# Moving the attention-norm mean and scale from the attnT bank into the output bank, with earlier release of the attnT bank

A Trainium2 kernel in raw Bass, reviewed for correctness before it was run.

## The reference

~~~python
import jax, jax.numpy as jnp
from jax import lax
import numpy as np
D_MODEL = 1024
BATCH = 1
SEQ = 512
DEPTH = 1
D_PLE = 256
N_ATTN_HEADS = 8
HEAD_DIM = 64
D_ATTN = N_ATTN_HEADS * HEAD_DIM
N_GMLP_GROUPS = 8
GMLP_GROUP_DIM = 64
D_GMLP = N_GMLP_GROUPS * GMLP_GROUP_DIM
D_MIX = D_ATTN + D_GMLP
D_IN_PROJ = 3 * D_ATTN + 2 * D_GMLP
D_FF = 4 * D_MODEL
MOBA_BLOCK = 256
MOBA_TOPK = 3
Q_CHUNK = 128
GMLP_CHUNK = 128
ROPE_THETA = 500000.0
ROPE_DIM = HEAD_DIM // 4
NORM_EPS = 1e-6
NEG_INF = -1e30
kernel_name = "hymba_moba_gmlp_hybrid_layer"
def rms_norm(x, g):
    xf = x.astype(jnp.float32)
    y = xf * lax.rsqrt(jnp.mean(xf * xf, axis=-1, keepdims=True) + NORM_EPS)
    return (y * g.astype(jnp.float32)).astype(x.dtype)
def layer_norm(x, g, b):
    xf = x.astype(jnp.float32)
    mu = jnp.mean(xf, axis=-1, keepdims=True)
    xc = xf - mu
    var = jnp.mean(xc * xc, axis=-1, keepdims=True)
    y = xc * lax.rsqrt(var + NORM_EPS) * g.astype(jnp.float32) + b.astype(jnp.float32)
    return y.astype(x.dtype)
def partial_rope(x, pos):
    half = ROPE_DIM // 2
    inv_freq = ROPE_THETA ** (-jnp.arange(half, dtype=jnp.float32) / half)
    ang = pos.astype(jnp.float32)[:, None] * inv_freq[None, :]
    cos = jnp.cos(ang)[None, :, None, :]
    sin = jnp.sin(ang)[None, :, None, :]
    xr = x[..., :ROPE_DIM].astype(jnp.float32)
    x1, x2 = xr[..., :half], xr[..., half:]
    rot = jnp.concatenate([x1 * cos - x2 * sin, x2 * cos + x1 * sin], axis=-1)
    return jnp.concatenate([rot.astype(x.dtype), x[..., ROPE_DIM:]], axis=-1)
def moba_attention(q, k, v):
    B, S, H, Dh = q.shape
    nb = -(-S // MOBA_BLOCK)
    pad = nb * MOBA_BLOCK - S
    k_p = jnp.pad(k, ((0, 0), (0, pad), (0, 0), (0, 0)))
    v_p = jnp.pad(v, ((0, 0), (0, pad), (0, 0), (0, 0)))
    k_blk = k_p.reshape(B, nb, MOBA_BLOCK, H, Dh).transpose(0, 3, 1, 2, 4)
    v_blk = v_p.reshape(B, nb, MOBA_BLOCK, H, Dh).transpose(0, 3, 1, 2, 4)
    k_mean = jnp.mean(k_blk.astype(jnp.float32), axis=3)
    pos = jnp.arange(S)
    own_blk = pos // MOBA_BLOCK
    gate = jnp.einsum('bshd,bhnd->bhsn', q.astype(jnp.float32), k_mean)
    past = jnp.arange(nb)[None, :] < own_blk[:, None]
    gate = jnp.where(past[None, None], gate, NEG_INF)
    topk = min(MOBA_TOPK, nb)
    _, sel = lax.top_k(gate, topk)
    sel_valid = sel < own_blk[:, None]
    scale = HEAD_DIM ** -0.5
    n_qc = S // Q_CHUNK
    qs = q * scale
    q_c = qs.reshape(B, n_qc, Q_CHUNK, H, Dh).transpose(0, 1, 3, 2, 4).reshape(B * n_qc, H, Q_CHUNK, Dh)
    sel_c = sel.reshape(B, H, n_qc, Q_CHUNK, topk).transpose(0, 2, 1, 3, 4).reshape(B * n_qc, H, Q_CHUNK, topk)
    val_c = sel_valid.reshape(B, H, n_qc, Q_CHUNK, topk).transpose(0, 2, 1, 3, 4).reshape(B * n_qc, H, Q_CHUNK, topk)
    b_idx = jnp.repeat(jnp.arange(B, dtype=jnp.int32), n_qc)
    c_idx = jnp.tile(jnp.arange(n_qc, dtype=jnp.int32), B)
    h_ix = jnp.arange(H)[:, None, None]
    n_sel = topk * MOBA_BLOCK
    def query_block(args):
        b, c, qc, selc, validc = args
        kb = k_blk[b]
        vb = v_blk[b]
        k_sel = kb[h_ix, selc]
        v_sel = vb[h_ix, selc]
        s_sel = jnp.einsum('hqd,hqnld->hqnl', qc, k_sel).astype(jnp.float32)
        s_sel = jnp.where(validc[..., None], s_sel, NEG_INF).reshape(H, Q_CHUNK, n_sel)
        i = (c * Q_CHUNK) // MOBA_BLOCK
        k_own = kb[:, i]
        v_own = vb[:, i]
        q_pos = c * Q_CHUNK + jnp.arange(Q_CHUNK)
        k_pos = i * MOBA_BLOCK + jnp.arange(MOBA_BLOCK)
        s_own = jnp.einsum('hqd,hld->hql', qc, k_own).astype(jnp.float32)
        s_own = jnp.where(k_pos[None, None, :] <= q_pos[None, :, None], s_own, NEG_INF)
        probs = jax.nn.softmax(jnp.concatenate([s_sel, s_own], axis=-1), axis=-1).astype(v.dtype)
        p_sel = probs[..., :n_sel].reshape(H, Q_CHUNK, topk, MOBA_BLOCK)
        p_own = probs[..., n_sel:]
        return (jnp.einsum('hqnl,hqnld->hqd', p_sel, v_sel)
                + jnp.einsum('hql,hld->hqd', p_own, v_own))
    o = lax.map(query_block, (b_idx, c_idx, q_c, sel_c, val_c))
    return o.reshape(B, n_qc, H, Q_CHUNK, Dh).transpose(0, 1, 3, 2, 4).reshape(B, S, H * Dh)
def gmlp_spatial_gating(u, gv, ln_g, ln_b, w_s, b_s):
    B, S, _ = gv.shape
    vn = layer_norm(gv, ln_g, ln_b)
    nc = S // GMLP_CHUNK
    vc = vn.reshape(B, nc, GMLP_CHUNK, N_GMLP_GROUPS, GMLP_GROUP_DIM)
    causal = jnp.tril(jnp.ones((GMLP_CHUNK, GMLP_CHUNK), dtype=bool))
    w = jnp.where(causal[None], w_s, 0.0)
    mixed = jnp.einsum('gts,bcsgd->bctgd', w, vc) + b_s.T[None, None, :, :, None]
    return u * mixed.reshape(B, S, D_GMLP)
def setup_inputs(seed: int = 0) -> dict:
    key = jax.random.key(seed)
    ks = jax.random.split(key, 20)
    f32 = jnp.float32
    def nrm(k, shape, scale):
        return jax.random.normal(k, shape, f32) * scale
    def gain(k, shape):
        return 1.0 + 0.05 * jax.random.normal(k, shape, f32)
    return {
        "x": jax.random.normal(ks[0], (BATCH, SEQ, D_MODEL), f32),
        "p": jax.random.normal(ks[1], (DEPTH, BATCH, SEQ, D_PLE), f32),
        "mix_pre_g": gain(ks[2], (DEPTH, D_MODEL)),
        "w_in": nrm(ks[3], (DEPTH, D_MODEL, D_IN_PROJ), D_MODEL ** -0.5),
        "gmlp_ln_g": gain(ks[4], (DEPTH, D_GMLP)),
        "gmlp_ln_b": nrm(ks[5], (DEPTH, D_GMLP), 0.02),
        "w_s": nrm(ks[6], (DEPTH, N_GMLP_GROUPS, GMLP_CHUNK, GMLP_CHUNK), GMLP_CHUNK ** -0.5),
        "b_s": 1.0 + 0.1 * jax.random.normal(ks[7], (DEPTH, N_GMLP_GROUPS, GMLP_CHUNK), f32),
        "attn_out_g": gain(ks[8], (DEPTH, D_ATTN)),
        "gmlp_out_g": gain(ks[9], (DEPTH, D_GMLP)),
        "w_o": nrm(ks[10], (DEPTH, D_MIX, D_MODEL), D_MIX ** -0.5),
        "mix_post_g": gain(ks[11], (DEPTH, D_MODEL)),
        "mlp_pre_g": gain(ks[12], (DEPTH, D_MODEL)),
        "w_up": nrm(ks[13], (DEPTH, D_MODEL, D_FF), D_MODEL ** -0.5),
        "w_down": nrm(ks[14], (DEPTH, D_FF, D_MODEL), D_FF ** -0.5),
        "mlp_post_g": gain(ks[15], (DEPTH, D_MODEL)),
        "w_ple": nrm(ks[16], (DEPTH, D_PLE, D_MODEL), D_PLE ** -0.5),
        "w_ple_gate": nrm(ks[17], (DEPTH, D_MODEL, D_MODEL), D_MODEL ** -0.5),
        "b_ple_gate": nrm(ks[18], (DEPTH, D_MODEL), 0.02),
        "ple_post_g": gain(ks[19], (DEPTH, D_MODEL)),
    }
def reference(x, p, mix_pre_g, w_in, gmlp_ln_g, gmlp_ln_b, w_s, b_s, attn_out_g,
              gmlp_out_g, w_o, mix_post_g, mlp_pre_g, w_up, w_down, mlp_post_g,
              w_ple, w_ple_gate, b_ple_gate, ple_post_g):
    B, S, _ = x.shape
    pos = jnp.arange(S, dtype=jnp.int32)
    h = x
    for i in range(DEPTH):
        hn = rms_norm(h, mix_pre_g[i])
        proj = jnp.einsum('bsd,de->bse', hn, w_in[i])
        q, k, v, u, gv = jnp.split(
            proj, [D_ATTN, 2 * D_ATTN, 3 * D_ATTN, 3 * D_ATTN + D_GMLP], axis=-1)
        q = partial_rope(q.reshape(B, S, N_ATTN_HEADS, HEAD_DIM), pos)
        k = partial_rope(k.reshape(B, S, N_ATTN_HEADS, HEAD_DIM), pos)
        v = v.reshape(B, S, N_ATTN_HEADS, HEAD_DIM)
        attn_out = moba_attention(q, k, v)
        gmlp_out = gmlp_spatial_gating(jax.nn.gelu(u, approximate=False),
                                       jax.nn.gelu(gv, approximate=False),
                                       gmlp_ln_g[i], gmlp_ln_b[i], w_s[i], b_s[i])
        mixed = jnp.concatenate([rms_norm(attn_out, attn_out_g[i]),
                                 rms_norm(gmlp_out, gmlp_out_g[i])], axis=-1)
        h = h + rms_norm(jnp.einsum('bse,ed->bsd', mixed, w_o[i]), mix_post_g[i])
        hn = rms_norm(h, mlp_pre_g[i])
        ff = jnp.square(jax.nn.relu(jnp.einsum('bsd,df->bsf', hn, w_up[i])))
        h = h + rms_norm(jnp.einsum('bsf,fd->bsd', ff, w_down[i]), mlp_post_g[i])
        gate = jax.nn.sigmoid(jnp.einsum('bsd,de->bse', h, w_ple_gate[i]) + b_ple_gate[i])
        ple = jnp.einsum('bsp,pd->bsd', p[i], w_ple[i]) * gate
        h = h + rms_norm(ple, ple_post_g[i])
    return h
_drawn_inputs = setup_inputs
def setup_inputs(seed=0):
    import zlib
    import numpy as np
    out = dict(_drawn_inputs(seed))
    spreads = {}
    factors = {}
    for name, (base, spread) in spreads.items():
        noise = np.random.default_rng([zlib.crc32(name.encode()), seed]).standard_normal(out[name].shape)
        drawn = base * np.exp(spread * noise) if base else spread * noise
        out[name] = __import__('jax').numpy.asarray(drawn.astype(out[name].dtype))
    for name, factor in factors.items():
        out[name] = (out[name] * factor).astype(out[name].dtype)
    return out
~~~

## The kernel before

This version passed the check below.

Parts that the change does not touch are left out, as marked.

~~~python
from contextlib import ExitStack
import concourse.bass as bass
from concourse import mybir
F32 = mybir.dt.float32
F32R = mybir.dt.float32r
BF16 = mybir.dt.bfloat16
ALU = mybir.AluOpType
ACT = mybir.ActivationFunctionType
AXIS_X = mybir.AxisListType.X
P = 128
D = 1024
SEQ = 512
TT = SEQ // P
KD = D // P
W = 512
HALVES = D // W
HEADS, DH = 8, 64
PAIRS = HEADS // 2
GROUPS, GD = 8, 64
D_PLE = 256
KP = D_PLE // P
D_FF = 4 * D
CHUNKS = D_FF // D
HALF_ROPE = DH // 4 // 2
EPS = 1e-6
NEG = -1e30
KIB = 1024
SCALE = DH ** -0.5
G_GV, G_U, G_Q, G_K, G_V, G_O0, G_O1, G_PLE, G_FF = range(9)
SLAB_PLE = 7 * KD
SLAB_UP = SLAB_PLE + HALVES * KP
STEPS = D_FF // W
LAST = STEPS - 1
SLAB_GATE = SLAB_UP + STEPS * KD
PAIRS_OF_SLABS = (SLAB_GATE + HALVES * KD) // 2
FIRST_PAIRS = KD // 2
UP_SLOTS = 12
PRODUCTS = 7
BANK_CHAIN, BANK_E, BANK_12, BANK_UP = 0, 2, 4, 6
BANK_OF_PRODUCT = (BANK_CHAIN, BANK_E, BANK_CHAIN, BANK_CHAIN, BANK_CHAIN, BANK_12, BANK_E)
BEGINS_BANK = (True, True, False, False, False, True, False)
T_RING, A_RING = 3, 4
def pair_in_stream(pair):
    first_up, first_gate = SLAB_UP // 2, SLAB_GATE // 2
    if pair < first_up:
# ... lines 46 to 52 left out
WARM_UP_MATMULS = 42
BANK_S, BANK_PT, BANK_O = 3, 5, 7
# ... lines 55 to 89 left out
X_PIECES = ((0, range(0, 4)), (1, range(0, 4)), (0, range(4, 8)), (1, range(4, 8)),
            (2, range(KD)), (3, range(KD)))
FIRST_ORDER = ("x0", 0, 1, 2, "x1", 3, "x2", 4, 5, "x3", 6, 7, "x4", "x5")
GATE_TILES = ((0, 0, W), (1, 0, W), (0, W, W), (1, W, W), (2, 0, W), (2, W, W), (3, 0, W),
# ... lines 94 to 96 left out
STEP_TILES = [(17, 0), (17, 4), (18, 0), (18, 4), (19, 0), (19, 4), (20, 0), (20, 4),
              (21, 0), (21, 4), (22, 0), (22, 4), (23, 0), (23, 4), (24, 0), (24, 4)]
STEP_SPLITS = {0: [G_O0 * KD + 2], 1: [G_O0 * KD + 4], 2: [G_O0 * KD + 6], 5: [G_O1 * KD],
               6: [G_O1 * KD + 2], 7: [G_O1 * KD + 4], 8: [G_O1 * KD + 6]}
def hymba_layer(nc, x, xT, pT, weights, columns, rope, ws, rows, out):
# ... lines 102 to 104 left out
    FILLED_FF = len(phase1)
    filled2 = {name: FILLED_FF + i + 1 for i, name in enumerate(tail)}
    with ExitStack() as ctx:
        top = [0]
        def place(name, shape, dt=F32, at=None):
            size = 2 if dt == BF16 else 4
            for n in shape[1:]:
# ... lines 112 to 180 left out
        ple_spill = nc.dram_tensor("ple_spill", (P, TT, D), F32, kind="Internal").ap()
        def ple_of(t):
            return ple_late[t // 2][:, t % 2, :]
        psum = ctx.enter_context(nc.psum_tensor("psum", [P, 8, W], F32))
# ... lines 185 to 204 left out
        def sem(name):
            return ctx.enter_context(nc.semaphore(name))
# ... lines 207 to 229 left out
        rinv_ready, inverse_drained, attn_ready, at_squared, at_summed, mean_filled, mean_ready = (
            sem("rinv_ready"), sem("inverse_drained"), sem("attn_ready"), sem("at_squared"), sem("at_summed"),
            sem("mean_filled"), sem("mean_ready"))
        at_rstd, at_spread, scale_filled, at_scaled = (sem("at_rstd"), sem("at_spread"), sem("scale_filled"),
                                                       sem("at_scaled"))
        o_squared, o_rstd, o_normed = sem("o_squared"), sem("o_rstd"), sem("o_normed")
        h1_squared, h1_rstd, hn_ready = sem("h1_squared"), sem("h1_rstd"), sem("hn_ready")
# ... lines 237 to 262 left out
        def gain_of(slab):
# ... lines 264 to 267 left out
            if SLAB_UP <= slab < SLAB_GATE:
                return mlp_pre((slab - SLAB_UP) % KD)
            return None
        def raw_place(slab):
            if slab < KD:
                return first_raw[slab // 4][:, slab % 4, :]
            return raw[:, slab % 4, :]
        drained = {}
        def a_block(step, half, rows):
            return f[step % 2][:, 2 * rows:2 * rows + 2, half * (W // 2):(half + 1) * (W // 2)]
# ... lines 278 to 286 left out
        FIRST_LAST = PRODUCTS * LAST
# ... lines 288 to 301 left out
        def _(dve):
            count = [0]
            def drained_by_dve(instruction, name):
                instruction.then_inc(dve_drained, 1)
                count[0] += 1
                drained[name] = (dve_drained, count[0])
            def split_lo(gain, source, place_at):
                high = w_hi[:, place_at, :].bitcast(F32)
                if gain is None:
                    nc.vector.tensor_tensor(w_lo[:, place_at, :], source, high, ALU.subtract
                                            ).then_inc(slab_lo, 1)
# ... lines 313 to 352 left out
            def mix_drain(i):
                bank = psum[:, bank1["mix", i], :]
                dve.wait_ge(filled, filled1["mix", i])
                if i == 0:
# ... lines 357 to 364 left out
            def qkT_lo(i):
                cut = slice(i % TT * P, (i % TT + 1) * P)
                high, low = ((qT_hi, qT_lo), (kT_hi, kT_lo))[i // TT]
                if i == TT:
                    dve.wait_ge(xT_lo_done, len(X_PIECES))
                turn_lo(("qkT", i), low[:, :, cut], high[:, :, cut], bank1["qkT", i])
            def gate_turn_lo(t):
                cut = slice(t * P, (t + 1) * P)
                turn_lo(("gateT", t), mixT_lo[:, 0:4, cut], mixT_hi[:, 0:4, cut], bank1["gateT", t])
            for n in range(16):
                if n:
# ... lines 376 to 385 left out
                if n == 11:
                    dve.wait_ge(gm_rstd, 1)
                    for t in range(TT):
                        nc.vector.tensor_scalar(u[:, t, :], u[:, t, :], rstd_gm[:, t:t + 1], None,
                                                ALU.mult).then_inc(gm_scaled, 1)
                if 12 <= n <= 15:
# ... lines 392 to 394 left out
            def row_maxima(unit):
                n = (unit // PAIRS + 1) * P
                dve.wait_ge(scores_ready, unit + 1)
                diagonal = psum[:, BANK_S:BANK_S + 2, n - P:n]
                nc.vector.tensor_tensor(diagonal, diagonal, causal[:, None, :].to_broadcast([P, 2, P]),
                                        ALU.add).then_inc(scores_masked, 1)
                dve.wait_ge(scores_masked, unit + 1)
                if unit >= 1:
                    dve.wait_ge(probs_ready, unit)
                nc.vector.tensor_reduce(row_max, psum[:, BANK_S:BANK_S + 2, 0:n], AXIS_X, ALU.max
                                        ).then_inc(max_found, 1)
                dve.wait_ge(max_found, unit + 1)
                nc.vector.tensor_scalar(neg_max, row_max, -SCALE, None, ALU.mult).then_inc(max_ready, 1)
            def drain_pt0(unit):
                n = (unit // PAIRS + 1) * P
                dve.wait_ge(pt_filled, 2 * unit + 1)
                nc.vector.tensor_copy(probsT[:, 0].rearrange("p k q -> p (k q)")[:, 0:n],
                                      psum[:, BANK_PT, 0:n]).then_inc(pt0_drained, 1)
            def attn_inverse(qt):
                dve.wait_ge(probs_ready, PAIRS * (qt + 1))
                sums = rowsum[:, PAIRS * qt:PAIRS * (qt + 1), :].rearrange("p a b -> p (a b)")
                nc.vector.reciprocal(attn[:].rearrange("p (h d) -> p h d", d=DH),
                                     sums[:, :, None].to_broadcast([P, HEADS, DH])).then_inc(rinv_ready, 1)
            def attn_columns(qt):
                dve.wait_ge(pv_done, PAIRS * (qt + 1))
                dve.wait_ge(inverse_drained, qt + 1)
                nc.vector.tensor_tensor(attn[:], psum[:, BANK_O, :], attn[:], ALU.mult).then_inc(attn_ready, 1)
            def attn_sum(qt):
                dve.wait_ge(at_squared, qt + 1)
                nc.vector.tensor_reduce(at_rows[:], junk[:, W:2 * W].rearrange("p (a q) -> p q a", a=PAIRS),
                                        AXIS_X, ALU.add).then_inc(at_summed, 1)
            def attn_mean(qt):
                dve.wait_ge(mean_filled, qt + 1)
                nc.vector.tensor_scalar(mean_at[:, qt:qt + 1], psum[:, bank1["attnT", qt], 0:1], EPS, None,
                                        ALU.add).then_inc(mean_ready, 1)
            def attn_spread(qt):
                dve.wait_ge(at_rstd, qt + 1)
                nc.vector.tensor_copy(at_rows[:], rstd_at[:, qt:qt + 1].to_broadcast([P, P])).then_inc(at_spread, 1)
            def attn_scale(qt):
                dve.wait_ge(scale_filled, qt + 1)
                by_pair = attn[:].rearrange("p (a q) -> p a q", a=PAIRS)
                scale = psum[:, bank1["attnT", qt], P:2 * P]
                nc.vector.tensor_tensor(by_pair, by_pair, scale[:, None, :].to_broadcast([P, PAIRS, P]),
                                        ALU.mult).then_inc(at_scaled, 1)
                drained["attnT", qt] = (at_scaled, qt + 1)
            def attn_lo(qt):
                cut = slice(qt * P, (qt + 1) * P)
                turned[0] += 1
                dve.wait_ge(turned_hi, turned[0])
                drained_by_dve(nc.vector.tensor_tensor(
                    mixT_lo[:, 4:8, cut], attn[:].rearrange("p (a q) -> p a q", a=PAIRS),
                    mixT_hi[:, 4:8, cut].bitcast(F32), ALU.subtract), ("attn_lo", qt))
            def add_mixed(t):
                if t == 0:
                    dve.wait_ge(post_loaded, 16)
                dve.wait_ge(o_rstd, t + 1)
                for half in range(HALVES):
                    n = 20 + 2 * t + half
                    bank = psum[:, bank1["proj", n], :]
                    cut = slice(half * W, (half + 1) * W)
                    nc.vector.scalar_tensor_tensor(out=bank, in0=bank, scalar=rstd_o[:, t:t + 1],
                                                   in1=gain_post[:, cut], op0=ALU.mult, op1=ALU.mult
                                                   ).then_inc(o_normed, 1)
                for half in range(HALVES):
                    n = 20 + 2 * t + half
                    bank = psum[:, bank1["proj", n], :]
                    cut = slice(half * W, (half + 1) * W)
                    dve.wait_ge(o_normed, 2 * t + half + 1)
                    drained_by_dve(nc.vector.tensor_tensor(h[:, t, cut], h[:, t, cut], bank, ALU.add),
                                   ("proj", n))
            def hn_turn_lo(i):
                t, j = divmod(i, 2)
                cut = slice(t * P, (t + 1) * P)
                turn_lo(("hT", i), actT_lo[:, 4 * j:4 * j + 4, cut], actT_hi[:, 4 * j:4 * j + 4, cut],
                        bank1["hT", i])
            for step in range(TT * PAIRS):
                row_maxima(step)
                if step >= 1:
                    drain_pt0(step - 1)
                if step >= 4 and step % 4 == 0:
                    attn_inverse(step // 4 - 1)
                if step >= 5 and step % 4 == 1:
                    attn_sum(step // 4 - 1)
                    attn_mean(step // 4 - 1)
                if step >= 6 and step % 4 == 2:
                    attn_scale(step // 4 - 1)
                    attn_lo(step // 4 - 1)
                for slab in STEP_SPLITS.get(step, ()):
                    splits(slab)
                if step >= 4 and step % 4 == 0:
                    attn_columns(step // 4 - 1)
                if step >= 5 and step % 4 == 1:
                    attn_spread(step // 4 - 1)
                if step == 11:
# ... lines 489 to 510 left out
            def ple_drain(i):
                half, t = divmod(i, TT)
                dve.wait_ge(filled, filled1["ple", i])
                drained_by_dve(nc.vector.tensor_copy(ple[:, t, half * W:(half + 1) * W],
                                                     psum[:, bank1["ple", i], :]), ("ple", i))
            ple_drain(0)
            add_mixed(3)
# ... lines 518 to 527 left out
            before_mlp = count[0] + 3
            drained["before_mlp"] = (dve_drained, before_mlp)
            def up_lo(step, k):
                splits(SLAB_UP + step * KD + k)
# ... lines 532 to 561 left out
            def add_product(n):
# ... lines 563 to 565 left out
                for j in range(2):
                    bank = psum[:, BANK_OF_PRODUCT[i] + j, :]
                    part = acc[:, 2 * second + j, half * W:(half + 1) * W]
                    if n == 0 and j == 0:
                        dve.wait_ge(ple_spilled, 16)
                    dve.wait_ge(product_filled, 2 * n + j + 1)
                    if step == 0 and i == 2:
                        nc.vector.tensor_scalar(part, bank, -1.0, None, ALU.mult).then_inc(product_added, 1)
                    elif step == 0 and i in (0, 1, 4):
                        nc.vector.tensor_copy(part, bank).then_inc(product_added, 1)
                    else:
# ... lines 577 to 719 left out
        def _(act):
# ... lines 721 to 723 left out
            def split_hi(slab, gain, source, place_at):
                if gain is None:
                    nc.scalar.activation(w_hi[:, place_at, :], source, ACT.Copy).then_inc(slab_hi, 1)
                else:
                    nc.scalar.activation(w_hi[:, place_at, :], source, ACT.Copy,
                                         scale=gain).then_inc(slab_hi, 1)
            def split_hi_pair(slab, free_at):
                pair = slab // 2
                act.wait_ge(raw_loaded[pair % 2], 16 * ((pair - FIRST_PAIRS) // 2 + 1))
                if free_at:
                    act.wait_ge(slab_used, free_at)
# ... lines 735 to 779 left out
            def proj_drain(n):
                group, t = divmod(n, TT)
                bank = psum[:, bank1["proj", n], :]
                if n < TT:
                    act.wait_ge(x_rstd, t + 1)
                act.wait_ge(filled, filled1["proj", n])
                rstd = rstd_x[:, t:t + 1]
                if group == G_GV:
                    last = nc.scalar.activation(gv[:, t, :], bank, ACT.Gelu, scale=rstd)
                elif group == G_U:
                    if t == 0:
                        act.wait_ge(xT_lo_done, len(X_PIECES))
                    last = nc.scalar.activation(u[:, t, :], bank, ACT.Gelu, scale=rstd)
                elif group in (G_Q, G_K):
                    i = n - 2 * TT
                    if i >= 2:
                        act.wait_ge(filled, filled1["qkT", i - 2])
                    last = nc.scalar.activation(work[:, i % 2, :], bank, ACT.Copy, scale=rstd)
                else:
                    last = nc.scalar.activation(v[:, t, :], bank, ACT.Copy, scale=rstd)
                last.then_inc(act_drained, 1)
                drained["proj", n] = (act_drained, n + 1)
            def qkT_hi(i):
                cut = slice(i % TT * P, (i % TT + 1) * P)
                if i == TT:
                    act.wait_ge(xT_lo_done, len(X_PIECES))
                turn_hi(filled1["qkT", i], (qT_hi, kT_hi)[i // TT][:, :, cut], bank1["qkT", i])
            for n in range(16):
                if n:
# ... lines 809 to 817 left out
                if n == 10:
                    act.dma_start(gain_post[:], rows["mix_post"]).then_inc(post_loaded, 16)
                if n == 10:
                    act.wait_ge(*drained["mix", 3])
                    for t in range(TT):
                        square(u[:, t, :], ss_gm[:, t:t + 1], gm_squared)
                if n >= 10:
                    qkT_hi(n - 10)
                proj_drain(n)
                if 12 <= n <= 15:
                    t = n - 12
                    turn_hi(filled1["gateT", t], mixT_hi[:, 0:4, t * P:(t + 1) * P],
                            bank1["gateT", t])
            qkT_hi(6)
            proj_drain(16)
            qkT_hi(7)
            def softmax(unit):
                n = (unit // PAIRS + 1) * P
                act.wait_ge(max_ready, unit + 1)
                for s in range(2):
                    last = nc.scalar.activation(probs[:, unit % 2, s, 0:n], psum[:, BANK_S + s, 0:n],
                                                ACT.Exp, bias=neg_max[:, s:s + 1], scale=SCALE,
                                                accum_out=rowsum[:, unit, s:s + 1])
                last.then_inc(probs_ready, 1)
            def drain_pt1(unit):
                n = (unit // PAIRS + 1) * P
                act.wait_ge(pt_filled, 2 * unit + 2)
                nc.scalar.activation(probsT[:, 1].rearrange("p k q -> p (k q)")[:, 0:n],
                                     psum[:, BANK_PT + 1, 0:n], ACT.Copy).then_inc(pt1_drained, 1)
            def drain_inverse(qt):
                act.wait_ge(filled, filled1["attnT", qt])
                nc.scalar.activation(attn[:], psum[:, bank1["attnT", qt], :], ACT.Copy
                                     ).then_inc(inverse_drained, 1)
            def square_attn(qt):
                act.wait_ge(attn_ready, qt + 1)
                if qt:
                    act.wait_ge(at_summed, qt)
                nc.scalar.activation(junk[:, W:2 * W], attn[:], ACT.Square).then_inc(at_squared, 1)
            def attn_hi(qt):
                act.wait_ge(at_scaled, qt + 1)
                nc.scalar.activation(mixT_hi[:, 4:8, qt * P:(qt + 1) * P],
                                     attn[:].rearrange("p (a q) -> p a q", a=PAIRS), ACT.Copy
                                     ).then_inc(turned_hi, 1)
            def square_out(t):
                for half in range(HALVES):
                    n = 20 + 2 * t + half
                    act.wait_ge(filled, filled1["proj", n])
                    square(psum[:, bank1["proj", n], :], ss_o[:, 2 * t + half:2 * t + half + 1], o_squared)
            def square_h1(t):
                act.wait_ge(*drained["proj", 21 + 2 * t])
                act.wait_ge(at_summed, min(t + 2, TT))
                square(h[:, t, :], ss_h[:, t:t + 1], h1_squared)
            def norm_h1(t):
                act.wait_ge(h1_rstd, t + 1)
                if t == 0:
                    act.wait_ge(filled, filled1["qkT", 7])
                else:
                    act.wait_ge(filled, filled1["hT", 2 * t - 1])
                nc.scalar.activation(work[:].rearrange("p a n -> p (a n)"), h[:, t, :], ACT.Copy,
                                     scale=rstd_h[:, t:t + 1]).then_inc(hn_ready, 1)
            def hn_turn_hi(i):
                t, j = divmod(i, 2)
                turn_hi(filled1["hT", i], actT_hi[:, 4 * j:4 * j + 4, t * P:(t + 1) * P], bank1["hT", i])
            for step in range(TT * PAIRS):
                if step >= 1:
                    drain_pt1(step - 1)
                softmax(step)
                if step >= 6 and step % 4 == 2:
                    attn_hi(step // 4 - 1)
                for slab in STEP_SPLITS.get(step, ()):
# ... lines 888 to 892 left out
                if step == 12:
                    square_h1(0)
                    norm_h1(0)
                if step >= 4 and step % 4 == 0:
                    drain_inverse(step // 4 - 1)
                    square_attn(step // 4 - 1)
# ... lines 899 to 929 left out
            split_hi_pair(SLAB_UP + 6, G_O1 * KD + 8)
            act.wait_ge(*drained["proj", 27])
            act.dma_start(gain_post[:], rows["mlp_post"]).then_inc(post_loaded, 16)
            def up_hi(step, k):
# ... lines 934 to 988 left out
            relu(0, 1)
            act.wait_ge(*drained["before_mlp"])
            act.dma_start(ple_spill, ple[:]).then_inc(ple_spilled, 16)
            f_square(0, 1)
# ... lines 993 to 1043 left out
            def square_down(t):
                act.wait_ge(*drained["down", 2 * t + 1])
                square(acc[:, t, :], ss_dn[:, t:t + 1], dn_squared)
            def h2_turn_hi(i):
                t, j = divmod(i, 2)
                turn_hi(filled2["h2T", i], actT_hi[:, 4 * j:4 * j + 4, t * P:(t + 1) * P], bank2["h2T", i])
            def sigmoid(i):
                t, c0, width = GATE_TILES[i]
                act.wait_ge(*drained["gate", i])
                z = acc[:, t, c0:c0 + width]
                nc.scalar.activation(z, z, ACT.Sigmoid).then_inc(sig_done, 1)
# ... lines 1055 to 1086 left out
        def _(pool):
# ... lines 1088 to 1099 left out
            nc.gpsimd.affine_select(out=causal[:], in_=causal[:], compare_op=ALU.is_ge, fill=NEG,
                                    base=0, pattern=[[-1, P]], channel_multiplier=1
                                    ).then_inc(constants_set, 1)
            nc.gpsimd.memset(mean_of_w[:], 1.0 / W).then_inc(constants_set, 1)
            pool.wait_ge(constants_set, 5)
            def rstd(target, sums, n, ready, halves=None):
                width = target.shape[1]
                tmp = pool_tmp[:, 0:width]
# ... lines 1108 to 1197 left out
            for t in range(TT):
                *before, last_tile = gate_tiles_of(t)
                total = D * EPS
                for i in before:
                    partial = ple_tmp[:, i % 2:i % 2 + 1]
                    pool.wait_ge(pl_squared, i + 1)
                    after(nc.gpsimd.tensor_scalar(partial, ss_pl[:, i:i + 1], total, None, ALU.add))
                    total = partial
                pool.wait_ge(pl_squared, last_tile + 1)
# ... lines 1207 to 1212 left out
        def _(sp):
# ... lines 1214 to 1232 left out
            def up_pair(step, i):
                pair = SLAB_UP // 2 + step * (KD // 2) + i
                j = pair % 2
                sp.wait_ge(slab_lo, 2 * pair - 2)
                sp.dma_start(raw[:, 2 * j:2 * j + 2, :], weights[pair_in_stream(pair)]
                             ).then_inc(raw_loaded[j], 16)
            def x_raw(step, rows, half):
# ... lines 1240 to 1285 left out
            sp.wait_ge(stored, 16 * len(order))
        @block.tensor
        def _(pe):
            last_use_pending = [False]
            def product(out, a_hi, a_lo, b_hi, b_lo, first, last, read_between=False):
                begin = nc.tensor.matmul(out, a_hi, b_hi, start=first, stop=False, skip_group_check=read_between)
                if last_use_pending[0]:
                    begin.then_inc(slab_used, 1)
                    last_use_pending[0] = False
                nc.tensor.matmul(out, a_hi, b_lo, start=False, stop=False, skip_group_check=read_between)
                return nc.tensor.matmul(out, a_lo, b_hi, start=False, stop=last, skip_group_check=read_between)
            def bank_free(names, banks, name):
                i = names.index(name)
                users = [n for n in names[:i] if banks[n] == banks[name]]
                if users:
                    pe.wait_ge(*drained[users[-1]])
            def rows_tile(out, k_range, act_hi, act_lo, t, slab, parts, slab_arrives, last_use,
                          columns=slice(0, W)):
# ... lines 1304 to 1313 left out
            def proj(n, k_range=range(KD)):
                name = ("proj", n)
                if k_range[0] == 0:
                    bank_free(phase1, bank1, name)
                out = psum[:, bank1[name], :]
                if n < 20:
                    group, t = divmod(n, TT)
                    for k in k_range:
                        if n < TT:
                            for i, (tile, ks) in enumerate(X_PIECES):
                                if tile == t and ks[0] == k:
                                    pe.wait_ge(xT_lo_done, i + 1)
                        rows_tile(out, (k,), actT_hi, actT_lo, t, group * KD, KD, t == 0, t == TT - 1)
                    return
                t, half = divmod(n - 20, HALVES)
                if t == 0 and half == 0 and k_range[0] == 0:
                    pe.wait_ge(*drained["gateT", TT - 1])
                if half == 0 and k_range[-1] == KD - 1:
                    pe.wait_ge(*drained["attn_lo", t])
                rows_tile(out, k_range, mixT_hi, mixT_lo, t, (G_O0 + half) * KD, KD, t == 0, t == TT - 1)
            def turn(names, banks, name, source):
                bank_free(names, banks, name)
                for j in range(4):
                    mm = nc.tensor.transpose(psum[:, banks[name], j * P:(j + 1) * P],
                                             source[:, j * P:(j + 1) * P], ident[:])
                mm.then_inc(filled, 1)
            def mix(i):
                name = ("mix", i)
                bank_free(phase1, bank1, name)
                if i == 0:
                    pe.wait_ge(ws_masked, 1)
                    pe.wait_ge(vn_ready, TT)
                for a in range(2):
                    g = 2 * i + a
                    out = psum[:, bank1[name], a * 256:(a + 1) * 256].rearrange("p (t d) -> p t d", d=GD)
                    mm = nc.tensor.matmul(out, wsT[:, g, :], gv[:, :, g * GD:(g + 1) * GD],
                                          start=True, stop=True)
                mm.then_inc(filled, 1)
            def turn_qk(i):
                pe.wait_ge(roped, i + 1)
                turn(phase1, bank1, ("qkT", i), work[:, i % 2, :])
            def turn_gate(t):
                pe.wait_ge(gm_scaled, t + 1)
                turn(phase1, bank1, ("gateT", t), u[:, t, :])
            def turn_hn(i):
                t, j = divmod(i, 2)
                pe.wait_ge(hn_ready, t + 1)
                turn(phase1, bank1, ("hT", i), work[:, j, :])
            def turn_inverse(qt):
                name = ("attnT", qt)
                pe.wait_ge(rinv_ready, qt + 1)
                turn(phase1, bank1, name, attn[:])
            def mean_square(qt):
                pe.wait_ge(at_summed, qt + 1)
                nc.tensor.matmul(psum[:, bank1["attnT", qt], 0:1], at_rows[:], mean_of_w[:],
                                 start=True, stop=True).then_inc(mean_filled, 1)
            def turn_scale(qt):
                pe.wait_ge(at_spread, qt + 1)
                nc.tensor.transpose(psum[:, bank1["attnT", qt], P:2 * P], at_rows[:], ident[:]
                                    ).then_inc(scale_filled, 1)
            pe.wait_ge(constants_set, 2)
            for _ in range(WARM_UP_MATMULS):
                nc.tensor.matmul(psum[:, BANK_O, 0:P], ident_bf[:], ident_bf[:], start=True, stop=True)
            for part in (range(0, 3), range(3, KD)):
                proj(0, part)
                proj(1, part)
            pe.wait_ge(constants_set, 4)
            for n in range(2, 17):
                if n - 1 in (8, 9):
                    mix(2 * (n - 9))
                    mix(2 * (n - 9) + 1)
                if n - 1 >= 9:
                    turn_qk(n - 10)
                if 12 <= n - 1 <= 15:
                    turn_gate(n - 13)
                proj(n)
            turn_qk(7)
            def scores(unit):
                qt, pair = divmod(unit, PAIRS)
                n = (qt + 1) * P
                if unit == 0:
                    pe.wait_ge(*drained["mix", 3])
                if pair == 0:
                    pe.wait_ge(*drained["qkT", TT + qt])
                if unit >= 1:
                    pe.wait_ge(probs_ready, unit)
                for s in range(2):
                    part = slice(s * DH, (s + 1) * DH)
                    mm = product(psum[:, BANK_S + s, 0:n],
                                 qT_hi[part, pair, qt * P:n], qT_lo[part, pair, qt * P:n],
                                 kT_hi[part, pair, 0:n], kT_lo[part, pair, 0:n], True, True)
                mm.then_inc(scores_ready, 1)
            def turn_probs(unit):
                qt = unit // PAIRS
                pe.wait_ge(probs_ready, unit + 1)
                if unit == 0:
                    pe.wait_ge(*drained["qkT", 2 * TT - 1])
                for s in range(2):
                    for k in range(qt + 1):
                        mm = nc.tensor.transpose(psum[:, BANK_PT + s, k * P:(k + 1) * P],
                                                 probs[:, unit % 2, s, k * P:(k + 1) * P], ident[:])
                    mm.then_inc(pt_filled, 1)
            def attend(unit):
                qt, pair = divmod(unit, PAIRS)
                if unit == 0:
                    pe.wait_ge(*drained["gateT", TT - 1])
                if pair == 0:
                    pe.wait_ge(act_drained, 16 + qt + 1)
                    if qt:
                        pe.wait_ge(attn_ready, qt)
                pe.wait_ge(pt0_drained, unit + 1)
                pe.wait_ge(pt1_drained, unit + 1)
                for k in range(qt + 1):
                    for s in range(2):
                        head = 2 * pair + s
                        mm = nc.tensor.matmul(psum[s * DH:(s + 1) * DH, BANK_O, pair * P:(pair + 1) * P],
                                              v[:, k, head * DH:(head + 1) * DH], probsT[:, s, k, :],
                                              start=(k == 0), stop=(k == qt))
                mm.then_inc(pv_done, 1)
            for step in range(TT * PAIRS):
                scores(step)
                if step >= 1:
                    turn_probs(step - 1)
                if step in (4, 8, 12):
                    turn_inverse(step // 4 - 1)
                if step in (6, 10, 14):
                    turn_scale(step // 4 - 1)
                n, k0 = STEP_TILES[step]
                proj(n, range(k0, k0 + 4))
                if step in (5, 9, 13):
                    mean_square(step // 4 - 1)
                if step >= 1:
                    attend(step - 1)
            turn_probs(15)
            proj(25, range(0, 4))
            pe.wait_ge(pt0_drained, TT * PAIRS)
            pe.wait_ge(pt1_drained, TT * PAIRS)
            turn_hn(0)
            turn_hn(1)
            turn_inverse(3)
            attend(15)
            proj(25, range(4, 8))
            turn_hn(2)
            turn_hn(3)
# ... lines 1458 to 1463 left out
            def ple_tile(i):
                half, t = divmod(i, TT)
                name = ("ple", i)
                bank_free(phase1, bank1, name)
                if i == 0:
                    pe.wait_ge(pT_lo_done, 1)
                rows_tile(psum[:, bank1[name], :], range(KP), pT_hi, pT_lo, t, SLAB_PLE + half * KP, KP,
                          t == 0, t == TT - 1)
            for i in range(3):
# ... lines 1473 to 1480 left out
            ple_tile(7)
            pe.wait_ge(*drained["hT", 7])
            def up_tile(step, j):
                i = 4 * step + j
                bank = bank_of_up(i)
                if i < 2:
                    pe.wait_ge(*drained[[name for name in phase1 if bank1[name] == bank][-1]])
                else:
                    pe.wait_ge(relu_done, i - 1)
# ... lines 1490 to 1499 left out
            def down_product(n):
# ... lines 1501 to 1505 left out
                for j in range(2):
                    if n < 2 and j == 0:
                        pe.wait_ge(*drained["before_mlp"])
                    if n >= back:
                        pe.wait_ge(product_added, 2 * (n - back) + j + 1)
                    cut = slice(j * P, (j + 1) * P)
                    for q in range(2):
                        mm = product(psum[:, BANK_OF_PRODUCT[i] + j, :], a_hi[a][:, q, cut], a_lo[a][:, q, cut],
                                     t_hi[t][:, q, :], t_lo[t][:, q, :], BEGINS_BANK[i] and q == 0, q == 1, read_between=True)
                    mm.then_inc(product_filled, 1)
            for j in range(4):
# ... lines 1517 to 1555 left out
            def gate_tile(i):
# ... lines 1557 to 1559 left out
                if c0 == 0:
                    pe.wait_ge(*drained["h2T", 2 * t + 1])
                rows_tile(psum[:, bank2["gate", i], 0:width], range(KD), actT_hi, actT_lo, t,
                          SLAB_GATE + half * KD, KD, t == 0, False, slice(first, first + width))
# ... lines 1564 to 1584 left out
def kernel(**inputs):
# ... lines 1586 to 1599 left out
    angle_rate = _np.float32(500000.0) ** (-_np.arange(HALF_ROPE, dtype=_np.float32) / _np.float32(HALF_ROPE))
    angle = _np.arange(SEQ, dtype=_np.float32)[:, None] * angle_rate[None, :].astype(_np.float32)
    cos, sin = _np.cos(angle), _np.sin(angle)
    rope = _np.stack([_np.concatenate([cos, cos], 1), _np.concatenate([sin, sin], 1)], 1)
    as_columns = lambda g: g.reshape(-1, P).T
    arrays = {
# ... lines 1606 to 1613 left out
        "ws": a["w_s"].transpose(2, 0, 1),
        "row_ln": _np.stack([a["gmlp_ln_g"], a["gmlp_ln_b"]])[None],
        "row_mix_post": a["mix_post_g"][None],
        "row_mlp_post": a["mlp_post_g"][None],
        "row_gate": _np.stack([a["b_ple_gate"], a["ple_post_g"]])[None],
    }
    nc = _bacc.Bacc("TRN2", target_bir_lowering=False, num_devices=1)
    aps, fed = {}, {}
    for name, value in arrays.items():
        fed[name + "_dram"] = _np.ascontiguousarray(value)
        aps[name] = nc.dram_tensor(name + "_dram", value.shape, _mybir.dt.float32, kind="ExternalInput").ap()
    out = nc.dram_tensor("out_dram", (SEQ, D), _mybir.dt.float32, kind="ExternalOutput").ap()
# ... lines 1626 to 1632 left out
~~~

## The change

The per-tile RMS norm of the attention output needs two small PSUM results: a one-column mean of squares and a 128-column transposed scale. The change places both in the last pair's columns of `BANK_O`, which are idle once `attn_columns` has read a tile and until pair 3 of the next tile is written. The bank of `("attnT", qt)` then only carries the transposed inverse sums, so it is released at `inverse_drained` rather than `at_scaled`, and later projection tiles can take it sooner. A new wait on `at_scaled` in `attend` keeps pair 3 from overwriting the scale before it is used.

~~~diff
--- before.py
+++ after.py
@@ -424,20 +424,19 @@
                 nc.vector.tensor_reduce(at_rows[:], junk[:, W:2 * W].rearrange("p (a q) -> p q a", a=PAIRS),
                                         AXIS_X, ALU.add).then_inc(at_summed, 1)
             def attn_mean(qt):
                 dve.wait_ge(mean_filled, qt + 1)
-                nc.vector.tensor_scalar(mean_at[:, qt:qt + 1], psum[:, bank1["attnT", qt], 0:1], EPS, None,
+                nc.vector.tensor_scalar(mean_at[:, qt:qt + 1], psum[:, BANK_O, W - P:W - P + 1], EPS, None,
                                         ALU.add).then_inc(mean_ready, 1)
             def attn_spread(qt):
                 dve.wait_ge(at_rstd, qt + 1)
                 nc.vector.tensor_copy(at_rows[:], rstd_at[:, qt:qt + 1].to_broadcast([P, P])).then_inc(at_spread, 1)
             def attn_scale(qt):
                 dve.wait_ge(scale_filled, qt + 1)
                 by_pair = attn[:].rearrange("p (a q) -> p a q", a=PAIRS)
-                scale = psum[:, bank1["attnT", qt], P:2 * P]
+                scale = psum[:, BANK_O, W - P:W]
                 nc.vector.tensor_tensor(by_pair, by_pair, scale[:, None, :].to_broadcast([P, PAIRS, P]),
                                         ALU.mult).then_inc(at_scaled, 1)
-                drained["attnT", qt] = (at_scaled, qt + 1)
             def attn_lo(qt):
                 cut = slice(qt * P, (qt + 1) * P)
                 turned[0] += 1
                 dve.wait_ge(turned_hi, turned[0])
@@ -847,8 +846,9 @@
             def drain_inverse(qt):
                 act.wait_ge(filled, filled1["attnT", qt])
                 nc.scalar.activation(attn[:], psum[:, bank1["attnT", qt], :], ACT.Copy
                                      ).then_inc(inverse_drained, 1)
+                drained["attnT", qt] = (inverse_drained, qt + 1)
             def square_attn(qt):
                 act.wait_ge(attn_ready, qt + 1)
                 if qt:
                     act.wait_ge(at_summed, qt)
@@ -1364,13 +1364,13 @@
                 pe.wait_ge(rinv_ready, qt + 1)
                 turn(phase1, bank1, name, attn[:])
             def mean_square(qt):
                 pe.wait_ge(at_summed, qt + 1)
-                nc.tensor.matmul(psum[:, bank1["attnT", qt], 0:1], at_rows[:], mean_of_w[:],
+                nc.tensor.matmul(psum[:, BANK_O, W - P:W - P + 1], at_rows[:], mean_of_w[:],
                                  start=True, stop=True).then_inc(mean_filled, 1)
             def turn_scale(qt):
                 pe.wait_ge(at_spread, qt + 1)
-                nc.tensor.transpose(psum[:, bank1["attnT", qt], P:2 * P], at_rows[:], ident[:]
+                nc.tensor.transpose(psum[:, BANK_O, W - P:W], at_rows[:], ident[:]
                                     ).then_inc(scale_filled, 1)
             pe.wait_ge(constants_set, 2)
             for _ in range(WARM_UP_MATMULS):
                 nc.tensor.matmul(psum[:, BANK_O, 0:P], ident_bf[:], ident_bf[:], start=True, stop=True)
@@ -1420,8 +1420,10 @@
                 if pair == 0:
                     pe.wait_ge(act_drained, 16 + qt + 1)
                     if qt:
                         pe.wait_ge(attn_ready, qt)
+                if pair == PAIRS - 1 and qt:
+                    pe.wait_ge(at_scaled, qt)
                 pe.wait_ge(pt0_drained, unit + 1)
                 pe.wait_ge(pt1_drained, unit + 1)
                 for k in range(qt + 1):
                     for s in range(2):
~~~

## The check

The check is the build for the chip, then a run in the instruction-level simulator with its race detector on. The run must end, and the outputs must be finite and agree with the reference within bounds. The ways it can end:

A. it passes
B. a data race: two accesses to the same memory (SBUF, PSUM or DRAM) that nothing orders, a PSUM bank conflict among them
C. a semaphore race: a wait that different increments can meet, or an increment or clear that is not ordered with a wait and can change what the wait sees
D. deadlock or hang: instructions wait on each other for ever, whether the build finds the cycle, the simulator stops, or the run times out
E. NaN or inf turns up in an output or on the way
F. wrong values: finite, but they differ from the reference by more than the check allows
G. a read of memory that was never written or still holds another tile's data, or an access out of bounds
H. the build refuses the kernel: no space, an operand or instruction that the hardware rules do not allow, or a check of the builder such as low-precision accumulation
I. the chip stops the program with an error

## The review, before the run

**Column lifetimes in `BANK_O` (bank 7).** `mean_square(qt)` writes column 384. It waits `at_summed >= qt + 1`, which follows `at_squared`, which follows `attn_ready`. The full-bank read in `attn_columns(qt)` is therefore over.

`turn_scale(qt)` overwrites columns 384:512 only after `at_spread`, which follows `at_rstd` and `mean_ready`. The mean has been read by then. Pair 3 of the next tile waits `pe.wait_ge(at_scaled, qt)`, so the scale has been read too. Byte by byte, the shown loop is safe.

**The same bank, other columns.** This place deserves the least trust. In step 5 the tensor engine issues `mean_square(0)` and then at once `attend(4)`, which is qt=1, pair 0. That writes bank 7, columns 0:128, on all four quadrants. Meanwhile the vector engine, released by `mean_filled`, runs `attn_mean(0)` and reads bank 7, column 384, on all 128 partitions.

What `attend(4)` waits for:
- `act_drained >= 18`: an earlier V drain.
- `attn_ready >= 1`: before `mean_square(0)`.
- `pt0_drained >= 5`: `drain_pt0(4)`, which stands before `attn_sum(0)` and `attn_mean(0)` in vector order.
- `pt1_drained >= 5`: on ScalarE, with no relation to the mean.

None of these comes after `attn_mean(0)`. The new wait applies only to `pair == PAIRS - 1`, that is `attend(7)`. No semaphore therefore orders the read against the four matmuls of `attend(4)`. The matmuls follow `mean_square` back to back, so they overlap in time as well. Steps 9 and 13 repeat this with `attend(8)` and `attend(12)`.

`attn_scale(0)` has the same hole. It reads bank 7, columns 384:512, after `scale_filled`, while `attend(5)` may write columns 128:256. `attend(5)` needs `pt0_drained >= 6`, which is signalled before `attn_scale(0)`. Only the intervening `proj` half tile gives it time, and that is not an order.

The Trainium skill's PSUM page says a TensorE write and a VectorE read of one bank and quadrant collide even at disjoint columns, and asks for guarding by bank. The old code satisfied that: the attnT bank stayed reserved until `at_scaled`. The other shown PSUM users also keep to whole banks, for example `pt_filled` per bank of the pair and `product_filled` per `j`. The old code thus gives no sign that sharing a bank by columns is tolerated.

**After the loop.** `mean_square(3)` and `turn_scale(3)` now hold bank 7 past `attn_ready` 4. The next phase-1 user of bank 7 is in lines left out. `bank_free` does not know of `BANK_O`, so this is a second, smaller doubt of the same kind.

**Accumulation bits.** Every `attend` closes its groups at `k == qt`. `mean_square` and `turn_scale` stand between attends, so their bank-wide clear breaks no open sum. Safe.

**attnT release.** `drained["attnT", qt] = (inverse_drained, qt + 1)` matches one increment per tile. It is set in the ScalarE block, before the tensor block is traced. Nothing shown reads that bank afterwards. Safe.

**Deadlock.** `attend(7)` runs in tensor step 8 and needs `at_scaled` 1. That comes from vector step 6, fed by `turn_scale(0)` in tensor step 6. `attend(11)` and `attend(15)` need 2 and 3, from vector steps 10 and 14. No cycle.

**Semaphores.** `at_scaled` rises once per tile on one engine and is never cleared. Safe.

**Shapes and numerics.** `W - P` is 384, and widths 1 and 128 match the old operands. The arithmetic is unchanged, and each read follows its write.

Chances: A 17%, B 73%, C 1%, D 2%, E 1%, F 2%, G 1%, H 2%, I 1%.

Forecast: B.

## The result

The version failed with a data race.

~~~text
PsumBankConflict: PSUM bank conflict (core 0): DVE READ(psum) and the earlier PE WRITE(psum) both use PSUM bank 7, partitions 0-31, and nothing orders them: the earlier instruction is PE instruction #642 and engine DVE is only synchronized with PE instructions through #639. Two engines may not access one 2048-byte PSUM bank within the same 32-partition quadrant at the same time, reads included and whether or not their bytes overlap (here partitions 0-63 on PE and 0-127 on DVE): the bank is one single-ported RAM per partition and the hardware does not arbitrate. On trn2 the NEFF runs to completion and NRT reports TRAINIUM_NC_ERROR_TYPE_PSUM_COLLISION (NRT_EXEC_COMPLETED_WITH_ERR, code 1004), a colliding read can return corrupted data and a colliding Activation or DVE write is mostly dropped; measured for every pairing of a PE write, an Activation read or write and a DVE read or write in one block, clean across quadrants and across banks. Order the two with a semaphore wait, or put them on different banks. (neuron-cc's scheduler fences such pairs, in a pass concourse does not run; Tile serializes the accesses to each PSUM bank.)
Prior Instruction I-3686 :  PE Matmult out=[dt.float32@psum_set+3584:[[4096, 64], [1, 128]]] in=[dt.float32@probsT_74_set+128:[[1024, 128], [1, 128]], dt.float32@v_72_set+512:[[2048, 128], [1, 64]]] start_tensor_calc=False stop_tensor_calc=True tile_size=(128, 64) tile_position=(0, 0) 
Current Instruction I-350 : DVE TensorScalarPtr wait:S[mean_filled]>=1 out=[dt.float32@stat_68_set+20:[[123, 128], [1, 1]]] in=[dt.float32@psum_set+3968:[[4096, 128], [1, 1]], 0.000001] op0=AluOpType.add reverse0=False op1=AluOpType.bypass reverse1=False apply_transpose=False is_tensor_scalar_addr=False is_scalar_tensor_tensor=False is_tensor_tensor_scan=False negate_second_output=False  update:S[mean_ready]++1
~~~

## The repair

A later version passed the same check. Against the failing version:

~~~diff
--- before.py
+++ after.py
@@ -1415,19 +1415,19 @@
                     mm.then_inc(pt_filled, 1)
             def attend(unit):
                 qt, pair = divmod(unit, PAIRS)
                 if unit == 0:
                     pe.wait_ge(*drained["gateT", TT - 1])
                 if pair == 0:
                     pe.wait_ge(act_drained, 16 + qt + 1)
                     if qt:
                         pe.wait_ge(attn_ready, qt)
-                if pair == PAIRS - 1 and qt:
+                if pair == 1 and qt:
                     pe.wait_ge(at_scaled, qt)
                 pe.wait_ge(pt0_drained, unit + 1)
                 pe.wait_ge(pt1_drained, unit + 1)
                 for k in range(qt + 1):
                     for s in range(2):
                         head = 2 * pair + s
                         mm = nc.tensor.matmul(psum[s * DH:(s + 1) * DH, BANK_O, pair * P:(pair + 1) * P],
                                               v[:, k, head * DH:(head + 1) * DH], probsT[:, s, k, :],
                                               start=(k == 0), stop=(k == qt))
@@ -1436,22 +1436,22 @@
                 scores(step)
                 if step >= 1:
                     turn_probs(step - 1)
                 if step in (4, 8, 12):
                     turn_inverse(step // 4 - 1)
                 if step in (6, 10, 14):
                     turn_scale(step // 4 - 1)
                 n, k0 = STEP_TILES[step]
                 proj(n, range(k0, k0 + 4))
+                if step >= 1:
+                    attend(step - 1)
                 if step in (5, 9, 13):
                     mean_square(step // 4 - 1)
-                if step >= 1:
-                    attend(step - 1)
             turn_probs(15)
             proj(25, range(0, 4))
             pe.wait_ge(pt0_drained, TT * PAIRS)
             pe.wait_ge(pt1_drained, TT * PAIRS)
             turn_hn(0)
             turn_hn(1)
             turn_inverse(3)
             attend(15)
             proj(25, range(4, 8))
~~~

## Which parts matter

Each of these was run through the same check:

- only the part of the repair at lines 1424 to 1424 (from `if pair == PAIRS - 1 and qt:`) of the failing version: failed with a data race, as before
- only the part of the repair at lines 1445 to 1448 (from `if step in (5, 9, 13):`) of the failing version: failed with a data race ("PsumBankConflict: PSUM bank conflict (core 0): PE WRITE(psum) and the earlier DVE READ(psum) both use PSUM bank 7, partitions 0-31, and nothing orders them: the earlier instruction is DVE instruction #125 and engine PE is only synchronized with DVE instructions through #124. Two engines may not access one 2048-byte PSUM bank within the same 32-partition quadrant at the same time, reads included and whether or not their bytes overlap (here partitions 0-127 on DVE and 0-63 on PE): the bank is one single-ported RAM per partition and the hardware does not ar")

## Why

**The fault.** The change moved the mean and the scale into columns 384:512 of `BANK_O`. It ordered the tensor engine's later writes only against the bytes it had moved, with `if pair == PAIRS - 1 and qt:` and `pe.wait_ge(at_scaled, qt)`. The hazard covers the whole bank within a quadrant, and pairs 0 to 2 of the next tile write the same bank.

**The reported pair.** Instruction I-350 waits `S[mean_filled]>=1` and reads `psum_set+3968`. That is 7·512 + 384, so it is `attn_mean(0)`.

The matmul writes `psum_set+3584`, which is bank 7, column 0, so pair 0. It reads `probsT` at offset 128 and `v` at offset 512, so s=0, k=1 and head 0. It stops the group, so qt=1. This is `attend(4)`, issued in step 5.

In step 5 the failing code issues `mean_square(0)` and then `attend(4)`. The matmuls of `attend(4)` run in the order k0 s0, k0 s1, k1 s0, k1 s1. If `mean_square(0)` is PE instruction #639, the third of these is #642, as the tool prints. `mean_filled` synchronizes the vector engine through #639 only.

In the other direction, `attend(4)` waits `act_drained`, `attn_ready`, `pt0_drained` and `pt1_drained`. None of these follows `attn_mean(0)`. On the vector engine `drain_pt0(4)` comes before it, and `pt1_drained` is signalled by ScalarE.

**The second hole.** In step 6 the tensor engine issues `turn_scale(0)`, half a projection tile, then `attend(5)`. The scale read in `attn_scale(0)` is released by `scale_filled`. `attend(5)` needs `pt0_drained` of 6, and `drain_pt0(5)` stands directly before `attn_scale(0)` in vector order.

**What the repair does.**
- Moving `mean_square` after `attend(step - 1)` puts the `attend(4)` matmuls before the increment of `mean_filled` in tensor order. The next write to bank 7 is `turn_scale(0)`, which waits `at_spread`. `attn_spread(0)` comes after `attn_mean(0)` on the vector engine.
- Waiting for `at_scaled` at `pair == 1` puts `attend(5)` after `attn_scale(0)`. Pairs 2 and 3 follow in tensor order, so the old protection of columns 384:512 remains.

Both parts are needed. The wait alone failed as before. The move alone failed on the reverse pair, a PE write after DVE instruction #125, with PE synchronized through #124. That fits `drain_pt0(5)` as #124 and `attn_scale(0)` as #125. The instruction lines of that run are not printed, so the match rests on code order.

Together the parts order the real accesses through semaphores and program order, so they cure the fault rather than hide it. Every changed line of the repair belongs to one of the two holes.

**Not settled.** The Pool engine's step between `mean_ready` and `at_rstd` is left out. Most of the calls for qt=3 after the loop, `mean_square(3)` and `turn_scale(3)` among them, are left out too. The repaired version passed without any shown change to them. The early release of the attnT bank through `inverse_drained` is also unchanged in the version that passed.

## On a chip

Yes, it can do harm whenever the two accesses meet in time: the page "PSUM — Partial Sum Buffer" of the Trainium skill reports that a TensorE write and a VectorE read of one bank and quadrant raise `PSUM_COLLISION` even at disjoint columns, that the run ends with status 1004, and that the colliding read mostly returns wrong data. Here a wrong mean or scale would enter the attention norm. Whether these particular instructions overlap on a chip was not run.

## The review in hindsight

The forecast was right in letter and in place. After finding the columns safe byte by byte, the review did not stop. It listed every semaphore that `attend(4)` waits for and checked each against `attn_mean(0)`: "None of these comes after `attn_mean(0)`." The tool's operands decode to exactly this pair.

It also named `attn_scale(0)` against `attend(5)` as a second hole, and noted that the half tile of `proj` between them "is not an order". The run with only the `mean_square` move failed on a vector read followed by a tensor write in bank 7, which fits that hole.

Its smaller doubt about bank 7 after the loop was not borne out, since the repaired version passes without a shown change there. The review marked it as resting on lines left out, so this is no real flaw.

## What to carry to other kernels

When a small PSUM result moves into free columns of a bank that another stream is still filling, guard it by bank and quadrant, not by column. For each reader on another engine, find the first later matmul into that bank, whichever columns it writes, and point to the semaphore that puts it after the read. Also check which matmuls follow the producer directly in tensor order: issuing the producer after them lets its own increment order them before the reader, but check first that none of them leaves a sum open in the bank, since a producer with `start=True` clears the bank's accumulation bits. Fix every reader in the bank, because here repairing one of two left the other race.
